# A change to a kernel

A Trainium2 kernel in Tile for eight cores. Each change is traced through the code before it is run; then its result is given, and at the end why.

## The inputs

From the reference program:

~~~python
D_MODEL = 1024
BATCH = 1
SEQ = 1024
DEPTH = 1
MIX_WIDTH = D_MODEL
GLA_WIDTH = MIX_WIDTH // 2
POOL_WIDTH = MIX_WIDTH - GLA_WIDTH
GLA_HEADS = 4
GLA_DV = GLA_WIDTH // GLA_HEADS
GLA_DK = GLA_DV // 2
GLA_KEY_WIDTH = GLA_HEADS * GLA_DK
GLA_GATE_RANK = 16
GLA_TAU = 16.0
GLA_CHUNK = 64
POOL_WINDOWS = (2, 4, 8, 16)
POOL_GROUPS = len(POOL_WINDOWS)
POOL_GROUP_WIDTH = POOL_WIDTH // POOL_GROUPS
PEER_HEADS = 8
PEER_NKEYS = 128
PEER_EXPERTS = PEER_NKEYS * PEER_NKEYS
PEER_QDIM = 256
PEER_HALF = PEER_QDIM // 2
PEER_TOPK = 16
PEER_TOKEN_BLOCK = 128
N_MOD = 6
EPS = 1e-6
IN_SIZES = (GLA_KEY_WIDTH, GLA_KEY_WIDTH, GLA_WIDTH, GLA_WIDTH, GLA_GATE_RANK, GLA_GATE_RANK, POOL_WIDTH)
IN_COLS = sum(IN_SIZES)
IN_SPLITS = tuple(int(s) for s in np.cumsum(IN_SIZES)[:-1])
kernel_name = "hybrid_gla_pool_peer_encoder_layer"
_drawn_inputs = setup_float32
def setup_float32(seed: int = 0) -> dict:
    key = jax.random.key(0)
    ks = jax.random.split(key, 24)
    L, D = DEPTH, D_MODEL
    f32 = jnp.float32
    def nrm(k, shape, scale):
        return jax.random.normal(k, shape, f32) * scale
    def gain(k, shape):
        return 1.0 + 0.01 * jax.random.normal(k, shape, f32)
    return {
        "x": jax.random.normal(ks[0], (BATCH, SEQ, D), f32),
        "c": jax.random.normal(ks[1], (BATCH, D), f32),
        "w_mod": nrm(ks[2], (L, D, N_MOD * D), 0.5 * D ** -0.5),
        "b_mod": nrm(ks[3], (L, N_MOD * D), 0.01),
        "g_pre_mix": gain(ks[4], (L, D)),
        "g_post_mix": gain(ks[5], (L, D)),
        "w_in": nrm(ks[6], (L, D, IN_COLS), D ** -0.5),
        "w_alpha_f": nrm(ks[7], (L, GLA_GATE_RANK, GLA_KEY_WIDTH), GLA_GATE_RANK ** -0.5),
        "b_alpha_f": nrm(ks[8], (L, GLA_KEY_WIDTH), 0.01),
        "w_alpha_b": nrm(ks[9], (L, GLA_GATE_RANK, GLA_KEY_WIDTH), GLA_GATE_RANK ** -0.5),
        "b_alpha_b": nrm(ks[10], (L, GLA_KEY_WIDTH), 0.01),
        "g_gla_head": gain(ks[11], (L, GLA_WIDTH)),
        "w_pool": nrm(ks[12], (L, POOL_GROUPS, POOL_GROUP_WIDTH, POOL_GROUP_WIDTH), POOL_GROUP_WIDTH ** -0.5),
        "pool_scale": gain(ks[13], (L, POOL_WIDTH)),
        "w_out": nrm(ks[14], (L, MIX_WIDTH, D), MIX_WIDTH ** -0.5),
        "g_pre_ffn": gain(ks[15], (L, D)),
        "g_post_ffn": gain(ks[16], (L, D)),
        "w_peer_q": nrm(ks[17], (L, D, PEER_HEADS * PEER_QDIM), D ** -0.5),
        "peer_sub_keys": nrm(ks[18], (L, PEER_HEADS, 2, PEER_NKEYS, PEER_HALF), PEER_HALF ** -0.5),
        "peer_u": nrm(ks[19], (L, PEER_EXPERTS, D), D ** -0.5),
        "peer_v": nrm(ks[20], (L, PEER_EXPERTS, D), PEER_HEADS ** -0.5),
    }
def setup_float32(seed=0):
    import zlib
    import numpy as np
    out = dict(_drawn_inputs(seed))
    spreads = {}
    factors = {'g_pre_mix': 2.835,
     'g_post_mix': 3.119,
     'b_alpha_f': 7.443,
     'b_alpha_b': 6.528,
     'g_gla_head': 4.303,
     'pool_scale': 3.539,
     'g_post_ffn': 8.0}
    for name, (base, spread) in spreads.items():
        noise = np.random.default_rng([zlib.crc32(name.encode()), seed]).standard_normal(out[name].shape)
        drawn = base * np.exp(spread * noise) if base else spread * noise
        out[name] = jnp.asarray(drawn.astype(out[name].dtype))
    for name, factor in factors.items():
        out[name] = (out[name] * factor).astype(out[name].dtype)
    return out
def setup_inputs():
    return {k: jnp.asarray(v).astype(jnp.bfloat16) for k, v in setup_float32(0).items()}
~~~

## The kernel

This version passes the check below. Parts that the changes do not touch are left out, as marked.

~~~python
import numpy as np
import concourse.bass as bass
from concourse import mybir
from concourse.kernels.custom_comms.mesh import (
    tile_mesh_allgather_device,
    tile_mesh_alltoall_device,
    tile_mesh_reducescatter_device,
)
A = mybir.AluOpType
AF = mybir.ActivationFunctionType
X = mybir.AxisListType.X
BF = mybir.dt.bfloat16
# ... lines 13 to 44 left out
    same = (j // 64) == (i // 64)
# ... lines 46 to 50 left out
def kernel(tc, ins, outs):
    nc = tc.nc
    V, S_, T, P, SY = nc.vector, nc.scalar, nc.tensor, nc.gpsimd, nc.sync
# ... lines 54 to 68 left out
    with tc.sbuf_pool(name="base", bufs=1) as bp, \
            tc.tile_pool(name="dram", bufs=1, space=bass.MemoryType.DRAM) as dp:
        gdr = dp.tile([16, 128], F32, name="gdr")
        zbr = dp.tile([192, 1], F32, name="zbr")
        scr = dp.tile([1, 1], F32, name="scr")
        ident = bp.tile([128, 128], F32, name="ident")
        identb = bp.tile([128, 128], BF, name="identb")
        onesf = bp.tile([128, 128], F32, name="onesf")
        UT = bp.tile([128, 8, 16, 128], BF, name="UT")
        vcol = bp.tile([128, 88], F32, name="vcol")
        mv = bp.tile([128, 48], F32, name="mv")
        xo = bp.tile([128, 1024], BF, name="xo")
        gs2 = bp.tile([128, 8], F32, name="gs2")
        gc = bp.tile([128, 16], F32, name="gc")
# ... lines 83 to 87 left out
        G2 = bp.tile([128, 1024], F32, name="G2")
        G1 = bp.tile([128, 1024], F32, name="G1")
# ... lines 90 to 96 left out
        P.affine_select(out=ident[:], in_=onesf[:], pattern=[[-1, 128]], compare_op=A.is_equal,
                        fill=0.0, base=0, channel_multiplier=1)
        V.tensor_copy(identb[:], ident[:])
        P.iota(iot[:], pattern=[[1, 128]], base=0, channel_multiplier=0)
        ps1_cm = tc.psum_pool(name="ps1", bufs=1)
        ps1 = ps1_cm.__enter__()
        pz_cm = tc.sbuf_pool(name="pz", bufs=1)
        pz = pz_cm.__enter__()
# ... lines 105 to 115 left out
        Wc = pz.tile([128, 8, 352], BF, name="Wc")
        wm2 = pz.tile([128, 4096], BF, name="wm2", tag="wm2")
        wAb = pz.tile([32, 128], BF, name="wAb")
        bab = pz.tile([128, 1], BF, name="bab")
        band = pz.tile([128, 5, 128], F32, name="band")
# ... lines 121 to 123 left out
        def vload(dst, names):
            r0 = 0
            for nm in names:
                n = ins[nm].shape[1] // 128
                SY.dma_start(out=dst[r0:r0 + n, :], in_=ins[nm][0, :].rearrange("(k p) -> k p", p=128))
                r0 += n
        xv = ins["x"][0].rearrange("(q e p) d -> p q e d", e=2, p=128)
        SY.dma_start(out=cT[:], in_=ins["c"][0, :].unsqueeze(1))
        SY.dma_start(out=wm1[:], in_=ins["w_mod"][0][:, 0:2048])
        SY.dma_start(out=xn[0][:], in_=xv[:, 0])
        SY.dma_start(out=Wc[:, :, 320:352], in_=win[:, :, 1536:1568])
        vload(vra, ("g_pre_mix", "b_mod"))
        SY.dma_start(out=wAb[0:16, 0:64], in_=ins["w_alpha_f"][0][:, bass.ds(hd * 64, 64)])
        SY.dma_start(out=wAb[16:32, 64:128], in_=ins["w_alpha_b"][0][:, bass.ds(hd * 64, 64)])
# ... lines 138 to 141 left out
        S_.activation(cth[:], c32[:], AF.Tanh)
        V.scalar_tensor_tensor(c32[:], cth[:], 1.0, c32[:], A.add, A.mult)
        V.tensor_copy(chl[:, 0:1], c32[:])
        V.tensor_tensor(chl[:, 1:2], c32[:], chl[:, 0:1], A.subtract)
        modp = pz.tile([128, 48], F32, name="modp")
        mg1 = pz.tile([128, 8, 16], F32, name="mg1")
        mg2 = bp.tile([128, 8, 32], F32, name="mg2")
        def mod_part(wmt, o, n, dst):
            mps = ps1.tile([128, 512], F32, name="mps", tag="zn", bufs=2)
            for j in range(n):
                T.matmul(mps[:, 2 * j:2 * j + 2], wmt[:, j * 128:(j + 1) * 128], chl[:], start=True, stop=True)
            V.tensor_reduce(modp[:, o:o + n], mps[:, 0:2 * n].rearrange("p (j t) -> p j t", t=2), X, A.add)
            tile_mesh_allgather_device(tc, dst[:], modp[:, o:o + n], "R p f -> S p R f", replica_groups=RG, stream=nxt())
        def mod_sum(src, o, n):
            V.tensor_reduce(mv[:, o:o + n], src[:].rearrange("p R f -> p f R"), X, A.add)
            V.tensor_tensor(mv[:, o:o + n], mv[:, o:o + n], vcol[:, 8 + o:8 + o + n], A.add)
        mod_part(wm1, 0, 16, mg1)
        SY.dma_start(out=scr[:], in_=modp[0:1, 0:1])
        xT = pz.tile([128, 8, 1024], BF, name="xT", tag="xT")
        ssx = pz.tile([128, 8], F32, name="ssx")
        junk = pz.tile([128, 1024], BF, name="junk", tag="jk")
        def x_tile(i, before=None):
            tp = ps1.tile([128, 1024], BF, name="tp", tag="tp", bufs=2)
            xi = xn[i // 2][:, i % 2, :]
            for k in range(8):
                T.transpose(tp[:, k * 128:(k + 1) * 128], xi[:, k * 128:(k + 1) * 128], identb[:])
            S_.activation(junk[:], xi, AF.Square, accum_out=ssx[:, i:i + 1])
            if before:
                before()
            V.tensor_copy(xT[:, :, i * 128:(i + 1) * 128], tp[:].rearrange("p (k t) -> p k t", k=8))
        SY.dma_start(out=xn[1][:], in_=xv[:, 1])
        SY.dma_start(out=xn[2][:], in_=xv[:, 2])
        SY.dma_start(out=xn[3][:], in_=xv[:, 3])
        SY.dma_start(out=Wc[:, :, 0:64], in_=win[:, :, bass.ds(hd * 64, 64)])
        SY.dma_start(out=Wc[:, :, 64:128], in_=win[:, :, bass.ds(hd * 64 + 256, 64)])
        SY.dma_start(out=Wc[:, :, 128:192], in_=win[:, :, bass.ds(pid * 64 + 512, 64)])
        SY.dma_start(out=Wc[:, :, 192:256], in_=win[:, :, bass.ds(pid * 64 + 1024, 64)])
        SY.dma_start(out=Wc[:, :, 256:320], in_=win[:, :, bass.ds(pid * 64 + 1568, 64)])
        SY.dma_start(out=bab[0:64, :], in_=ins["b_alpha_f"][0, bass.ds(hd * 64, 64)].unsqueeze(1))
        SY.dma_start(out=bab[64:128, :], in_=ins["b_alpha_b"][0, bass.ds(hd * 64, 64)].unsqueeze(1))
        SY.dma_start(out=glac[:], in_=glac_d[:, :])
        vload(vrb, ("g_post_mix", "g_pre_ffn", "g_post_ffn", "g_gla_head", "pool_scale"))
        SY.dma_start(out=wm2[:], in_=ins["w_mod"][0][:, 2048:6144])
        SY.dma_start(out=band[:], in_=bands_d[bass.ds(hd, 1), :, :, :].rearrange("o p a b -> (o p) a b"))
        SY.dma_start(out=xo[:], in_=ins["x"][0, bass.ds(pid * 128, 128), :])
        gsc = pz.tile([128, 8], F32, name="gsc")
# ... lines 188 to 190 left out
        W2 = pz.tile([128, 8, 2, 320], BF, name="W2")
        wA4 = pz.tile([128, 128], BF, name="wA4")
        wA = pz.tile([32, 128], F32, name="wA")
        aHL = pz.tile([128, 1024], BF, name="aHL", tag="waT")
        rstdN = pz.tile([128, 8], F32, name="rstdN")
        rbc = pz.tile([128, 1024], F32, name="rbc")
        u = [ps1.tile([64, 512], F32, name=f"u{hf}", tag=f"A{hf}", bufs=1) for hf in range(2)]
        g = [None, None]
        def u_mm(hf):
            for k in range(8):
                T.matmul(u[hf][:], Wa[:, k].rearrange("p a b -> p (a b)"), xT[:, k, hf * 512:(hf + 1) * 512],
                         start=k == 0, stop=k == 7)
        def a_hi(hf):
            S_.activation(aHL[0:64, hf * 512:(hf + 1) * 512], u[hf][:], AF.Copy)
        def a_lo(hf):
            sl = slice(hf * 512, (hf + 1) * 512)
            V.tensor_tensor(aHL[64:128, sl], u[hf][:], aHL[0:64, sl], A.subtract)
        def g_mm(hf):
            g[hf] = ps1.tile([128, 512], F32, name="g", tag="tp", bufs=2)
            T.matmul(g[hf][:], wA4[:], aHL[:, hf * 512:(hf + 1) * 512], start=True, stop=True)
        def rstd_x(hf):
            c = slice(hf * 4, hf * 4 + 4)
            V.tensor_scalar(rstdN[:, c], ssx[:, c], 1.0 / 1024, EPS, A.mult, A.add)
            P.tensor_tensor(rstdN[:, c], rstdN[:, c], nh[:, c], A.pow)
        def rb_mm(hf):
            rb = ps1.tile([128, 512], F32, name="rb", tag="zn", bufs=2)
            for i in range(4):
                T.matmul(rb[:, i * 128:(i + 1) * 128], rstdN[:, hf * 4 + i:hf * 4 + i + 1].to_broadcast([128, 128]), ident[:],
                         start=True, stop=True)
            S_.activation(rbc[:, hf * 512:(hf + 1) * 512], rb[:], AF.Copy)
        x_tile(0)
        x_tile(1)
        vps = ps1.tile([128, 1024], BF, name="vps", tag="tp", bufs=2)
        T.transpose(vps[:, 0:56], vra[:], identb[0:56, 0:56])
        V.tensor_copy(vcol[:, 0:56], vps[:, 0:56])
        wps = ps1.tile([128, 512], F32, name="wps", tag="zn", bufs=2)
        for _ in range(5):
            T.matmul(wps[:], identb[:], xT[:, 0:4, 0:128], start=True, stop=True)
# ... lines 229 to 231 left out
        mod_sum(mg1, 0, 16)
        V.scalar_tensor_tensor(gsc[:], mv[:, 8:16], 1.0, vcol[:, 0:8], A.add, A.mult)
        V.tensor_tensor(Waf[:], Wc[:, :, 320:352], gsc[:].unsqueeze(2).to_broadcast([128, 8, 32]), A.mult)
        V.tensor_copy(Wa[:, :, 0, :], Waf[:])
        V.tensor_tensor(Wa[:, :, 1, :], Waf[:], Wa[:, :, 0, :], A.subtract)
        x_tile(2)
        x_tile(3, before=lambda: rstd_x(0))
        V.tensor_copy(shl[:, :, 0], mv[:, 0:8])
        V.tensor_tensor(shl[:, :, 1], mv[:, 0:8], shl[:, :, 0], A.subtract)
        x_tile(4)
        x_tile(5)
        u_mm(0)
        x_tile(6)
        x_tile(7, before=lambda: rstd_x(1))
        a_hi(0)
        a_lo(0)
        rb_mm(0)
        u_mm(1)
        for k in range(8):
            if k < 4:
                P.tensor_scalar(W2[:, k, 0, 0:128], Wc[:, k, 0:128], gsc[:, k:k + 1], None, A.mult)
            else:
                S_.activation(W2[:, k, 0, 0:128], Wc[:, k, 0:128], AF.Copy, scale=gsc[:, k:k + 1])
            V.scalar_tensor_tensor(W2[:, k, 1, 0:128], Wc[:, k, 0:128], gsc[:, k:k + 1], W2[:, k, 0, 0:128], A.mult, A.subtract)
        a_hi(1)
        a_lo(1)
        rb_mm(1)
        g_mm(0)
        warm = pz.tile([128, 1], F32, name="warm")
        S_.activation(warm[:], nh[:, 0:1], AF.Softplus)
        zs_ = ps1.tile([128, 512], F32, name="zs_", tag="zn", bufs=2)
        for o, p, c0, c1 in ((0, 32, 320, 352), (2, 128, 0, 128), (4, 128, 128, 256), (6, 64, 256, 320)):
            for k in range(8):
                T.matmul(zs_[0:p, o:o + 2], Wc[:, k, c0:c1], shl[:, k, :], start=k == 0, stop=k == 7)
        za = pz.tile([32, 1], F32, name="za")
        zqd = pz.tile([128, 1], F32, name="zqd")
        zkd = pz.tile([128, 1], F32, name="zkd")
        zvd = pz.tile([128, 2], F32, name="zvd")
        ZB = pz.tile([128, 192], F32, name="ZB")
        V.tensor_reduce(za[:], zs_[0:32, 0:2], X, A.add)
        for o in (0, 64):
            V.tensor_reduce(zqd[o:o + 64, :], zs_[0:64, 2:4], X, A.add)
            V.tensor_reduce(zkd[o:o + 64, :], zs_[64:128, 2:4], X, A.add)
        V.tensor_reduce(zvd[:, 0:1], zs_[:, 4:6], X, A.add)
        V.tensor_reduce(zvd[0:64, 1:2], zs_[0:64, 6:8], X, A.add)
        SY.dma_start(out=zbr[0:128, :], in_=zvd[:, 0:1])
        SY.dma_start(out=zbr[128:192, :], in_=zvd[0:64, 1:2])
        SY.dma_start(out=ZB[:], in_=zbr[:, :].rearrange("a b -> b a").to_broadcast([128, 192]))
        g_mm(1)
        nba = pz.tile([128, 1], F32, name="nba")
        pa_cm.__exit__(None, None, None)
        pw_cm = tc.sbuf_pool(name="pw", bufs=1, side="right", reuse_waits="tile")
        pw = pw_cm.__enter__()
        wout = pw.tile([128, 8, 1024], BF, name="wout")
        wpool = pw.tile([128, 4, 128], BF, name="wpool")
        skT = pw.tile([128, 16, 128], BF, name="skT")
        sk = pw.tile([128, 16, 128], BF, name="sk")
        uv = ins["peer_u"][0].rearrange("(j p) d -> p j d", p=128)
        us = [pw.tile([128, 2, 1024], BF, name=f"us{n}") for n in range(4)]
        def u_load(j2):
            SY.dma_start(out=us[j2][:], in_=uv[:, 2 * j2:2 * j2 + 2, :])
        for j2 in range(4):
            u_load(j2)
        SY.dma_start(out=wpool[:], in_=ins["w_pool"][0].rearrange("g c d -> c g d"))
        SY.dma_start(out=sk[:], in_=ins["peer_sub_keys"][0].rearrange("h s n d -> n (h s) d"))
        for q in range(2):
            SY.dma_start(out=wout[:, 4 * q:4 * q + 4, :],
                         in_=ins["w_out"][0].rearrange("(k p) n -> p k n", p=128)[:, 4 * q:4 * q + 4, :])
        units = [16, 17] + list(range(16))
        turn = [0]
        def u_units(n, eng=None):
            for _ in range(n):
                if not units:
                    return
                j = units.pop(0)
                tp = ps1.tile([128, 1024], BF, name="tp", tag="tp", bufs=2)
                src = us[j // 2][:, j % 2, :] if j < 16 else sk[:, (j - 16) * 8:(j - 16) * 8 + 8, :].rearrange("p a b -> p (a b)")
                for k in range(8):
                    T.transpose(tp[:, k * 128:(k + 1) * 128], src[:, k * 128:(k + 1) * 128], identb[:])
                dst = UT[:, :, j, :] if j < 16 else skT[:, (j - 16) * 8:(j - 16) * 8 + 8, :]
                turn[0] += 1
                if eng == "A" or (eng is None and turn[0] % 2):
                    S_.activation(dst, tp[:].rearrange("p (k t) -> p k t", k=8), AF.Copy)
                else:
                    V.tensor_copy(dst, tp[:].rearrange("p (k t) -> p k t", k=8))
        zu = ps1.tile([128, 512], F32, name="zu", tag="zn", bufs=2)
        T.matmul(zu[:, 0:1], wA[:], za[:], start=True, stop=True)
        V.scalar_tensor_tensor(nba[:], zu[:, 0:1], -1.0, bab[:], A.mult, A.subtract)
        sp = pz.tile([128, 1024], F32, name="sp", tag="g1")
# ... lines 321 to 326 stand in the diff
            S_.activation(sp[:, sl], sp[:, sl], AF.Softplus, scale=-1.0, bias=nba[:, 0:1])
        qk = ps1.tile([128, 1024], F32, name="qk", tag="B", bufs=1)
        def qk_mm(hf, hl, ks=range(8)):
            for k in ks:
                T.matmul(qk[:, hf * 512:(hf + 1) * 512], W2[:, k, hl, 0:128], xT[:, k, hf * 512:(hf + 1) * 512],
# ... lines 332 to 413 stand in the diff
            for i in range(4):
                sl = slice((hf * 4 + i) * 128, (hf * 4 + i + 1) * 128)
                T.matmul(sf[:, i, :], k2[0:64, sl], q2[0:64, sl], start=True, stop=True)
                T.matmul(sb[:, i, :], k2[64:128, sl], q2[64:128, sl], start=True, stop=True)
# ... lines 418 to 468 stand in the diff
        def band_mm(i, m, src, last=False):
            prods = ((0, 0), (0, 1), (1, 0)) if m in (0, 2) else ((0, 0), (0, 1))
            for n, (bh, zh) in enumerate(prods):
                T.matmul(pp[:, i, :], bandb[:, bh, m, :], pzb[:, zh, src, :], start=first[0],
                         stop=last and n == len(prods) - 1)
                first[0] = False
        for i in range(8):
            band_mm(i, 0 if i == 0 else (2 if i == 7 else 1), i)
            if i > 0:
                band_mm(i, 3, i - 1, last=i == 7)
            if i < 7:
# ... lines 480 to 487 stand in the diff
                rows = slice(64 if n == 0 else 0, 64 if n == 15 else 128)
                T.matmul(O[e * 64:e * 64 + 64, i, :], q2[rows, n * 64:n * 64 + 64],
                         Sx[rows, n + 1:n + 1 + 1024 - 15:16], start=False, stop=i == 7)
        S_.activation(osq, O[:], AF.Square)
# ... lines 492 to 497 stand in the diff
        wq = p2.tile([128, 8, 2048], BF, name="wq")
        us += [p2.tile([128, 2, 1024], BF, name=f"us{n}") for n in range(4, 8)]
        wqv = ins["w_peer_q"][0].rearrange("(k p) n -> p k n", p=128)
        SY.dma_start(out=wq[:, 0:1, :], in_=wqv[:, 0:1, :])
        for j2 in range(4, 8):
            u_load(j2)
        for k in range(1, 8):
            SY.dma_start(out=wq[:, k:k + 1, :], in_=wqv[:, k:k + 1, :])
        mh = p2.tile([128, 8, 128], BF, name="mh")
        ml = p2.tile([128, 8, 128], BF, name="ml")
        ph = p2.tile([128, 4, 128], BF, name="ph")
        pl = p2.tile([128, 4, 128], BF, name="pl")
        junk = p2.tile([128, 1024], BF, name="junk2")
        hp = p2.tile([128, 2, 512], F32, name="hp")
        def split(dst, src, scales):
            for f in range(4):
                if f < 2:
                    S_.activation(hp[:, dst, f * 128:(f + 1) * 128], src[0][:, f, :], AF.Copy,
                                  scale=vcol[:, scales + f:scales + f + 1])
                else:
                    V.tensor_scalar(hp[:, dst, f * 128:(f + 1) * 128], src[1][:, f - 2, :],
                                    vcol[:, scales + f:scales + f + 1], None, A.mult)
            d = mh[:, dst * 4:dst * 4 + 4, :].rearrange("p a b -> p (a b)")
            V.tensor_copy(d, hp[:, dst, :])
            V.tensor_tensor(ml[:, dst * 4:dst * 4 + 4, :].rearrange("p a b -> p (a b)"), hp[:, dst, :], d, A.subtract)
        tpl = ps1.tile([128, 4, 128], F32, name="tpl", tag="tp", bufs=2)
        for f in range(4):
            T.transpose(tpl[:, f, :], rcvP[:, 2 * f:2 * f + 2, :].rearrange("p a b -> p (a b)"), ident[:])
        S_.activation(ph[:], tpl[:], AF.Copy)
        V.tensor_tensor(pl[:], tpl[:], ph[:], A.subtract)
        yt = [ps1.tile([128, 2, 128], F32, name="yt", tag="zn", bufs=2) for _ in range(2)]
        for g in range(4):
            T.matmul(yt[g // 2][:, g % 2, :], wpool[:, g, :], ph[:, g, :], start=True, stop=False)
            T.matmul(yt[g // 2][:, g % 2, :], wpool[:, g, :], pl[:, g, :], start=False, stop=True)
        split(1, yt, 84)
        del yt
        u_units(1, "A")
        mx = [ps1.tile([128, 512], F32, name=f"mx{hf}", tag=f"A{hf}", bufs=1) for hf in range(2)]
        def mix(fs, hf, start, stop):
            for hl in range(2):
                for f in fs:
                    T.matmul(mx[hf][:], (mh, ml)[hl][:, f, :], wout[:, f, hf * 512:(hf + 1) * 512],
                             start=start and f == fs[0] and hl == 0, stop=stop and f == fs[-1] and hl == 1)
        mix((4, 5, 6, 7), 0, True, False)
        rsh = p2.tile([128, 4], F32, name="rsh")
        rv = rcvG[:].rearrange("p (h e) f -> p h e f", e=2)
        onN = p2.tile([128, 4, 2, 64], F32, name="onN")
        V.tensor_tensor(rsh[:], rv[:, :, 0, 64], rv[:, :, 1, 64], A.add)
        V.tensor_scalar(rsh[:], rsh[:], 1.0 / 128, EPS, A.mult, A.add)
        P.tensor_tensor(rsh[:], rsh[:], nh[:, 0:4], A.pow)
        V.tensor_tensor(onN[:], rv[:, :, :, 0:64], rsh[:].unsqueeze(2).unsqueeze(3).to_broadcast([128, 4, 2, 64]), A.mult)
        ton = [ps1.tile([128, 2, 128], F32, name="ton", tag="zn", bufs=2) for _ in range(2)]
        for f in range(4):
            T.transpose(ton[f // 2][:, f % 2, :], onN[:, f, :, :].rearrange("p a b -> p (a b)"), ident[:])
        mix((4, 5, 6, 7), 1, True, False)
        split(0, ton, 80)
        del ton
        sm = p2.tile([128, 8], F32, name="sm")
        def rstd(dst, a):
            V.tensor_tensor(dst, sm[:, a:a + 1], sm[:, a + 1:a + 2], A.add)
            V.tensor_scalar(dst, dst, 1.0 / 1024, EPS, A.mult, A.add)
            P.tensor_tensor(dst, dst, nh[:, 0:1], A.pow)
        mg = p2.tile([128, 1024], F32, name="mg")
        for hf in range(2):
            sl = slice(hf * 512, (hf + 1) * 512)
            mix((0, 1, 2, 3), hf, False, True)
            S_.activation(junk[:, sl], mx[hf][:], AF.Square, accum_out=sm[:, hf:hf + 1])
            if hf:
                rstd(sm[:, 2:3], 0)
            V.tensor_tensor(mg[:, sl], mx[hf][:], G1[:, sl], A.mult)
        u_units(2, "A")
        for hf in range(2):
            sl = slice(hf * 512, (hf + 1) * 512)
            V.scalar_tensor_tensor(x1[:, sl], mg[:, sl], sm[:, 2:3], xo[:, sl], A.mult, A.add)
            S_.activation(junk[:, sl], x1[:, sl], AF.Square, accum_out=sm[:, 4 + hf:5 + hf])
        u_units(1, "V")
        rstd(sm[:, 6:7], 4)
        u_units(3, "A")
        h2n = p2.tile([128, 1024], F32, name="h2n")
        h2lo = p2.tile([128, 8, 128], BF, name="h2lo")
        h2f = p2.tile([128, 8, 128], F32, name="h2f")
        th2s = []
        for hf in range(2):
            V.tensor_scalar(h2n[:, hf * 512:(hf + 1) * 512], x1[:, hf * 512:(hf + 1) * 512], sm[:, 6:7], None, A.mult)
            th2 = ps1.tile([128, 4, 128], F32, name="th2", tag="zn", bufs=2)
            for i in range(4):
                T.transpose(th2[:, i, :], h2n[:, (hf * 4 + i) * 128:(hf * 4 + i + 1) * 128], ident[:])
            th2s.append(th2)
            for i in range(4):
                k = hf * 4 + i
                if hf == 0:
                    S_.activation(h2hi[:, k, :], th2[:, i, :], AF.Identity, scale=gs2[:, k:k + 1], bias=mv[:, 24 + k:25 + k])
                else:
                    V.tensor_scalar(h2hi[:, k, :], th2[:, i, :], gs2[:, k:k + 1], mv[:, 24 + k:25 + k], A.mult, A.add)
        tile_mesh_allgather_device(tc, h2a[:].rearrange("p k (R t) -> p k R t", R=8), h2hi[:],
                                   "R p k t -> S p k R t", replica_groups=RG, stream=nxt())
        for hf in range(2):
            for i in range(4):
                k = hf * 4 + i
                if hf == 0:
                    S_.activation(h2f[:, k, :], th2s[hf][:, i, :], AF.Identity, scale=gs2[:, k:k + 1], bias=mv[:, 24 + k:25 + k])
                else:
                    V.tensor_scalar(h2f[:, k, :], th2s[hf][:, i, :], gs2[:, k:k + 1], mv[:, 24 + k:25 + k], A.mult, A.add)
        del th2s, th2
        V.tensor_tensor(h2lo[:], h2f[:], h2hi[:], A.subtract)
        dbg("x1", x1[:]); dbg("h2hi", h2hi[:]); dbg("h2lo", h2lo[:])
        u_units(2, "A")
# ... lines 605 to 607 left out
        def s_mm(g):
            qh, ql = qhl[g]
            spn = ps1.tile([128, 4, 128], F32, name="spn", tag="tp", bufs=2)
# ... lines 611 to 613 left out
            V.scalar_tensor_tensor(sP[:, g * 4:g * 4 + 4, :], spn[:].bitcast(I32), -128,
                                   iot[:, None, :].to_broadcast([128, 4, 128]), A.bitwise_and, A.bitwise_or)
# ... lines 616 to 620 left out
        for g in range(4):
            qp = ps1.tile([128, 4, 128], F32, name="qp", tag="zn", bufs=2)
            for m in range(4):
                for hl, k in [(0, k) for k in range(8)] + ([(1, k) for k in range(8)] if g else []):
                    T.matmul(qp[:, m, :], wq[:, k, (g * 4 + m) * 128:(g * 4 + m + 1) * 128],
                             (h2hi, h2lo)[hl][:, k, :], start=k + hl == 0 and (g > 0 or m == 0), stop=k + hl == 8)
                if g and m == 1:
                    s_mm(g - 1)
                elif g and m % 2 == 0:
                    u_units(1, "A")
# ... lines 631 to 636 left out
            S_.activation(qh[:], qp[:], AF.Copy)
            V.tensor_tensor(ql[:], qp[:], qh[:], A.subtract)
            qhl[g] = (qh, ql)
        u_units(32, "A")
# ... lines 641 to 645 left out
        with tc.sbuf_pool(name="p3", bufs=1, reuse_waits="tile") as p3, tc.psum_pool(name="ps3", bufs=1, reuse_waits="tile") as ps3, \
# ... lines 647 to 657 left out
            def a_blocks(n):
                for _ in range(n):
# ... lines 660 to 666 left out
                    S_.activation(Ag[:, hf * 4:hf * 4 + 4, j, :], pa_[:], AF.Gelu)
            a_blocks(8)
            with tc.sbuf_pool(name="pt", bufs=1, reuse_waits="tile") as pt:
# ... lines 670 to 677 left out
                for dst, src in ((cand, vv), (code, ixf)):
                    o = 0
                    for a, n in ((0, 16), (1, 8), (2, 5), (3, 4), (4, 3), (5, 2), (6, 2), (7, 2)):
                        V.tensor_tensor(dst[:, :, o:o + n], src[:, :, 1, 0:n],
                                        src[:, :, 0, a:a + 1].to_broadcast([128, 8, n]), A.add)
                        o += n
                    V.tensor_tensor(dst[:, :, 42:50], src[:, :, 0, 8:16], src[:, :, 1, 0:1].to_broadcast([128, 8, 8]), A.add)
                c8 = pt.tile([128, 8, 16], F32, name="c8")
                ct = pt.tile([128, 8, 50], F32, name="ct")
                def top16(dst, src):
                    for h in range(8):
                        V.max(dst[:, h, 0:8], src[:, h, :])
                        V.match_replace(ct[:, h, :], dst[:, h, 0:8], src[:, h, :], -3.0e38)
                        V.max(dst[:, h, 8:16], ct[:, h, :])
                pos = pt.tile([128, 50], F32, name="pos")
                posk = pt.tile([128, 50], F32, name="posk")
                P.iota(pos[:], pattern=[[-1, 50]], base=63, channel_multiplier=0, allow_small_or_imprecise_dtypes=True)
                V.tensor_scalar(posk[:], pos[:], 16384.0, None, A.mult)
                V.tensor_tensor(code[:], code[:], posk[:, None, :].to_broadcast([128, 8, 50]), A.add)
# ... lines 697 to 699 left out
                V.tensor_tensor(ex[:], cand[:], c1[:].to_broadcast([128, 8, 50]), A.subtract)
                S_.activation(ex[:], ex[:], AF.Exp)
# ... lines 702 to 704 left out
                V.tensor_tensor(msk[:], cand[:], c8[:, :, 15:16].to_broadcast([128, 8, 50]), A.is_ge)
                V.tensor_tensor(code[:], code[:], msk[:], A.mult)
                V.scalar_tensor_tensor(ex[:], ex[:], 0.5, pos[:, None, :].to_broadcast([128, 8, 50]), A.mult, A.add)
# ... lines 708 to 723 left out
                V.tensor_tensor(kg[:], kg[:], pf[:], A.subtract)
                zs = pt.tile([128, 8], F32, name="zs")
                V.tensor_reduce(zs[:], kg[:], X, A.add)
                V.reciprocal(zs[:], zs[:])
                V.tensor_tensor(i12[:, 2, :].rearrange("p (a b) -> p a b", b=16), kg[:],
                                zs[:].unsqueeze(2).to_broadcast([128, 8, 16]), A.mult)
# ... lines 730 to 738 left out
            with tc.sbuf_pool(name="pe", bufs=1, reuse_waits="tile") as pe:
                Gr = [pe.tile([128, 8, 16, 32], BF, name=f"Gr{n}") for n in range(NP)]
                def c_mul(pn, hf, jh):
                    sel = (slice(None), slice(hf * 4, hf * 4 + 4), slice(jh * 8, jh * 8 + 8))
                    a = Ag[sel + (slice(pn * 32, pn * 32 + 32),)]
                    V.tensor_tensor(a, a, Gr[pn][sel], A.mult)
                with tc.sbuf_pool(name="pg", bufs=1, reuse_waits="tile") as pg:
                    io3 = pg.tile([128, 128, CH], BF, name="io3")
                    P.iota(io3[:], pattern=[[1, 128], [0, CH]], base=0, channel_multiplier=0,
                           allow_small_or_imprecise_dtypes=True)
                    for pn in range(NP):
# ... lines 750 to 753 left out
                        for q in range(32 // CH):
# ... lines 755 to 758 left out
                            V.tensor_tensor(E1[:], io3[:], i1T[:, None, t0:t0 + CH].to_broadcast(bsh), A.is_equal)
                            V.tensor_tensor(E2[:], io3[:], i2T[:, None, t0:t0 + CH].to_broadcast(bsh), A.is_equal)
                            V.tensor_tensor(E2[:], E2[:], gT[:, None, t0:t0 + CH].to_broadcast(bsh), A.mult)
                            for b in range(CH // 4):
# ... lines 763 to 770 left out
                                S_.activation(Gs[:].rearrange("p s j t -> p (s j) t")[:, :, tt:tt + 4],
                                              gq[:].rearrange("p t e -> p e t"), AF.Copy)
# ... lines 773 to 782 left out
                with tc.sbuf_pool(name="py", bufs=1, reuse_waits="tile") as py:
                    ob = py.tile([128, 1024], BF, name="ob")
                    sm2 = py.tile([128, 4], F32, name="sm2")
                    jk = py.tile([128, 1024], BF, name="jk")
# ... lines 787 to 797 left out
                    for t in range(16):
                        SY.dma_start(out=G2t[t * 4:t * 4 + 4, :], in_=gdr[8:16, :].rearrange("(a e) d -> a (e d)", e=2))
# ... lines 800 to 808 left out
                    def b_piece(c, q, after=None, then=None):
# ... lines 810 to 814 left out
                        for a in range(nd):
# ... lines 816 to 821 left out
                            S_.activation(Y[:, :, a, :] if c < 3 else Yt[:, :, :, a], ypv, AF.Copy)
# ... lines 823 to 826 left out
                    def tree(c, q):
# ... lines 828 to 831 left out
                        V.tensor_tensor(r4[:, :, 0:w], f[:, 0:4], f[:, 4:8], A.add)
                        V.tensor_tensor(r4[:, 0:2, 0:w], r4[:, 0:2, 0:w], r4[:, 2:4, 0:w], A.add)
                        V.tensor_tensor(rb[:, 0:w], r4[:, 0, 0:w], r4[:, 1, 0:w], A.add)
# ... lines 835 to 850 left out
                    def finish(c):
                        t0, n = CHK[c]
                        ts = slice(t0, t0 + n)
                        for dq in range(2):
                            sl = slice(dq * 512, (dq + 1) * 512)
                            S_.activation(jk[ts, sl], y2[dq][ts], AF.Square, accum_out=sm2[ts, dq:dq + 1])
                            V.tensor_tensor(yg[ts, sl], y2[dq][ts], G2[ts, sl], A.mult)
                        V.tensor_tensor(sm2[ts, 2:3], sm2[ts, 0:1], sm2[ts, 1:2], A.add)
                        S_.activation(sm2[ts, 3:4], sm2[ts, 2:3], AF.Sqrt, scale=1.0 / 1024, bias=epst[ts, 0:1])
                        V.reciprocal(sm2[ts, 3:4], sm2[ts, 3:4])
                        V.scalar_tensor_tensor(ob[ts], yg[ts], sm2[ts, 3:4], x1[ts], A.mult, A.add)
                    def send(c):
                        t0, n = CHK[c]
                        ts = slice(t0, t0 + n)
# ... lines 865 to 868 left out
                    S_.activation(sm2[:, 0:1], epst[:], AF.Sqrt)
# ... lines 870 to 887 left out
                    S_.activation(jk[0:64, 0:256], y3[0:64], AF.Square, accum_out=sm2[0:64, 3:4])
                    T.matmul(sq[:], blk[:], sm2[0:64, 3:4], start=True, stop=True)
                    V.tensor_tensor(ygt[:], y3[0:64], G2t[:], A.mult)
                    S_.activation(sm2[0:64, 2:3], sq[:], AF.Sqrt, bias=epst[0:64, 0:1])
                    ot = py.tile([64, 8, 256], BF, name="ot")
                    with tc.collective(replica_groups=RG, shared_outs=[ot[:]], sems=1, stream=nxt()) as cc:
                        (recv,) = cc.sems
                        V.reciprocal(sm2[0:64, 2:3], sm2[0:64, 2:3])
                        V.scalar_tensor_tensor(obt[:], ygt[:], sm2[0:64, 2:3], x1t[:], A.mult, A.add)
# ... lines 897 to 899 left out
~~~

## The check

Each version is built for the chip and then run in the instruction-level simulator with its race detector on. The run must end, and the outputs must be finite and agree with the reference within bounds. A version can fail by a data race, a semaphore race, a deadlock, NaN or inf, wrong values, a read of memory that it has not written, or a refusal by the build. The simulator fills memory that was never written with NaN and refuses most reads of bytes that still belong to an earlier tile. Tile gives a tile its slot at its first write; tiles of one tag take their slots in the order in which the code first writes them, while other ready work may be reordered; a deadlock over slots is found when the kernel is built. The race detector takes semaphore waits and drains, with what follows from them, as order. Queue order serves between TensorE's matmuls and transposes, except in the row-tile case below; on another engine it does not order a compute instruction's write after an earlier compute instruction's read, whatever the distance. It also counts as data races, when nothing orders them, two engines on one PSUM bank and 32-partition quadrant, reads included; two matmuls from different row tiles of one tiling mode into one bank and quadrant; and two Pool instructions in which different Q7 cores both read or both write the same 16 partitions, the cores being counted from each operand's start partition. A wait on an engine's compute instruction covers its earlier compute instructions. Most reads of SBUF or PSUM bytes last written under another tensor's name are refused, padding included.

## Change 1, to the kernel above

~~~diff
--- before.py
+++ after.py
@@ -321,6 +321,14 @@
         Bc = pz.tile([128, 1024], F32, name="Bc", tag="Bc")
         eb = pz.tile([128, 1032], F32, name="eb", tag="g2")
         enb = pz.tile([128, 1024], F32, name="enb", tag="g3")
+        w2t = pz.tile([128, 2, 192], F32, name="w2t", tag="jk")
+        def w2_hi(ks):
+            for k in ks:
+                S_.activation(W2[:, k, 0, 128:320], Wc[:, k, 128:320], AF.Copy, scale=gsc[:, k:k + 1])
+                if k < 6:
+                    P.tensor_scalar(w2t[:, k % 2, :], Wc[:, k, 128:320], gsc[:, k:k + 1], None, A.mult)
+                    P.tensor_tensor(W2[:, k, 1, 128:320], w2t[:, k % 2, :], W2[:, k, 0, 128:320], A.subtract)
+        w2_hi(range(3))
         for hf in range(2):
             sl = slice(hf * 512, (hf + 1) * 512)
             V.tensor_tensor(sp[:, sl], g[hf][:], rbc[:, sl], A.mult)
@@ -332,82 +340,96 @@
                          start=k + hl == 0, stop=k + hl == 8)
         qk_mm(0, 0)
         qk_mm(0, 1)
-        for k in range(8):
-            S_.activation(W2[:, k, 0, 128:320], Wc[:, k, 128:320], AF.Copy, scale=gsc[:, k:k + 1])
+        w2_hi(range(3, 8))
         for hf in range(2):
             sl = slice(hf * 512, (hf + 1) * 512)
             V.tensor_tensor_scan(Bc[0:64, sl], glac[0:64, 256:768], sp[0:64, sl], 0.0, A.mult, A.add)
             V.tensor_tensor_scan(Bc[64:128, sl][:, ::-1], glac[64:128, 256:768], sp[64:128, sl][:, ::-1], 0.0, A.mult, A.add)
-            if hf == 0:
-                mod_part(wm2, 16, 32, mg2)
-        for k in range(8):
+        for k in range(6, 8):
             V.scalar_tensor_tensor(W2[:, k, 1, 128:320], Wc[:, k, 128:320], gsc[:, k:k + 1], W2[:, k, 0, 128:320],
                                    A.mult, A.subtract)
+        mod_part(wm2, 16, 32, mg2)
         S_.activation(eb[:, 0:1024], Bc[:], AF.Exp, scale=-1.0 / 16)
         S_.activation(enb[:], Bc[:], AF.Exp, scale=1.0 / 16)
         vpb = ps1.tile([128, 1024], BF, name="vpb", tag="tp", bufs=2)
         T.transpose(vpb[:, 0:32], vrb[:], identb[0:32, 0:32])
         qk_mm(1, 0)
         qk_mm(1, 1)
-        zN = pz.tile([128, 8, 192], F32, name="zN")
-        def z_tile(i):
-            zn = ps1.tile([128, 512], F32, name="zn", tag="zn", bufs=2)
-            for k in range(8):
-                for hl in range(2):
-                    T.matmul(zn[:, 0:192], xT[:, k, i * 128:(i + 1) * 128], W2[:, k, hl, 128:320],
-                             start=k + hl == 0, stop=k + hl == 8)
-            if i < 6:
-                S_.activation(zN[:, i, :], zn[:, 0:192], AF.Copy, scale=rstdN[:, i:i + 1])
-                P.tensor_tensor(zN[:, i, :], zN[:, i, :], ZB[:], A.add)
-            else:
-                V.scalar_tensor_tensor(zN[:, i, :], zn[:, 0:192], rstdN[:, i:i + 1], ZB[:], A.mult, A.add)
         q2 = pz.tile([128, 1024], F32, name="q2")
         k2 = pz.tile([128, 1024], F32, name="k2")
         gam = pz.tile([128, 16], F32, name="gam")
         gz = pz.tile([128, 16], F32, name="gz")
-        for dst, o in ((k2, 64), (q2, 0)):
-            for hf in range(2):
-                sl = slice(hf * 512, (hf + 1) * 512)
-                V.tensor_tensor(dst[o:o + 64, sl], qk[o:o + 64, sl], rbc[o:o + 64, sl], A.mult)
-        z_tile(0)
-        S_.activation(k2[0:64, :], k2[64:128, :], AF.Copy)
-        z_tile(1)
-        S_.activation(q2[64:128, :], q2[0:64, :], AF.Copy)
-        z_tile(2)
-        ebv = eb[:, 0:1024].rearrange("p (n c) -> p n c", c=64)
-        V.tensor_copy(gam[0:64, :], ebv[0:64, :, 63])
-        V.tensor_copy(gam[64:128, :], ebv[64:128, :, 0])
-        V.tensor_copy(gz[:], gam[:])
-        V.memset(gz[0:64, 0:1], 0.0)
-        V.memset(gz[64:128, 15:16], 0.0)
-        V.scalar_tensor_tensor(k2[:], k2[:], zkd[:, 0:1], enb[:], A.add, A.mult)
-        ke = pz.tile([128, 1024], F32, name="ke", tag="g1")
-        V.tensor_tensor(ke[:].rearrange("p (n c) -> p n c", c=64), k2[:].rearrange("p (n c) -> p n c", c=64),
-                        gam[:].unsqueeze(2).to_broadcast([128, 16, 64]), A.mult)
-        V.scalar_tensor_tensor(q2[:], q2[:], zqd[:, 0:1], eb[:, 0:1024], A.add, A.mult)
-        V.tensor_copy(vcol[:, 56:88], vpb[:, 0:32])
-        mod_sum(mg2, 16, 32)
-        V.tensor_tensor(gc[:, 0:8], mv[:, 16:24], vcol[:, 56:64], A.mult)
-        V.tensor_tensor(gc[:, 8:16], mv[:, 40:48], vcol[:, 72:80], A.mult)
-        V.scalar_tensor_tensor(gs2[:], mv[:, 32:40], 1.0, vcol[:, 64:72], A.add, A.mult)
+        gz3 = pz.tile([128, 64, 16], F32, name="gz3", tag="g1")
+        for hf in range(2):
+            sl = slice(hf * 512, (hf + 1) * 512)
+            V.tensor_tensor(k2[64:128, sl], qk[64:128, sl], rbc[64:128, sl], A.mult)
+            V.tensor_tensor(q2[0:64, sl], qk[0:64, sl], rbc[0:64, sl], A.mult)
+            S_.activation(k2[0:64, sl], k2[64:128, sl], AF.Copy)
+            S_.activation(q2[64:128, sl], q2[0:64, sl], AF.Copy)
+            if hf == 0:
+                ebv = eb[:, 0:1024].rearrange("p (n c) -> p n c", c=64)
+                V.tensor_copy(gam[0:64, :], ebv[0:64, :, 63])
+                V.tensor_copy(gam[64:128, :], ebv[64:128, :, 0])
+                V.tensor_copy(gz[:], gam[:])
+                V.memset(gz[0:64, 0:1], 0.0)
+                V.memset(gz[64:128, 15:16], 0.0)
+            V.scalar_tensor_tensor(k2[:, sl], k2[:, sl], zkd[:, 0:1], enb[:, sl], A.add, A.mult)
+            V.scalar_tensor_tensor(q2[:, sl], q2[:, sl], zqd[:, 0:1], eb[:, sl], A.add, A.mult)
+        S_.activation(gz3[:], gz[:, None, :].to_broadcast([128, 64, 16]), AF.Copy)
+        zN = pz.tile([128, 8, 192], F32, name="zN")
         keN = pz.tile([128, 8, 128], F32, name="keN", tag="Bc")
-        for hf in range(2):
+        pzb = pz.tile([128, 2, 8, 64], BF, name="pzb", tag="waT")
+        bandb = pz.tile([128, 2, 5, 128], BF, name="bandb", tag="Wu")
+        def z_cols(c0, hf):
+            zn = ps1.tile([128, 8, 64], F32, name="zn", tag="zn", bufs=2)
+            for i in range(4):
+                for k in range(8):
+                    for hl in range(2):
+                        T.matmul(zn[:, i, :], xT[:, k, (hf * 4 + i) * 128:(hf * 4 + i + 1) * 128],
+                                 W2[:, k, hl, 128 + c0:192 + c0], start=k + hl == 0, stop=k + hl == 8)
+            for i in range(4):
+                t = hf * 4 + i
+                if c0 == 0:
+                    V.scalar_tensor_tensor(zN[:, t, 0:64], zn[:, i, :], rstdN[:, t:t + 1], ZB[:, 0:64], A.mult, A.add)
+                else:
+                    S_.activation(zN[:, t, c0:c0 + 64], zn[:, i, :], AF.Copy, scale=rstdN[:, t:t + 1])
+            if c0:
+                hs = slice(hf * 4, hf * 4 + 4)
+                P.tensor_tensor(zN[:, hs, c0:c0 + 64], zN[:, hs, c0:c0 + 64],
+                                ZB[:, None, c0:c0 + 64].to_broadcast([128, 4, 64]), A.add)
+            if c0 == 128:
+                S_.activation(pzb[:, 0, hs], zN[:, hs, 128:192], AF.Copy)
+                P.tensor_tensor(pzb[:, 1, hs], zN[:, hs, 128:192], pzb[:, 0, hs], A.subtract)
+        def k_nat(hf):
             kp = ps1.tile([128, 512], F32, name="kp", tag="tp", bufs=2)
             for i in range(4):
-                T.transpose(kp[:, i * 128:(i + 1) * 128], ke[:, (hf * 4 + i) * 128:(hf * 4 + i + 1) * 128], ident[:])
+                T.transpose(kp[:, i * 128:(i + 1) * 128], k2[:, (hf * 4 + i) * 128:(hf * 4 + i + 1) * 128], ident[:])
             S_.activation(keN[:, hf * 4:hf * 4 + 4, :].rearrange("p a b -> p (a b)"), kp[:], AF.Copy, scale=0.125)
-        u_units(1, "A")
-        z_tile(3)
-        bandb = pz.tile([128, 2, 5, 128], BF, name="bandb", tag="Wu")
-        pzb = pz.tile([128, 2, 8, 64], BF, name="pzb", tag="waT")
-        P.tensor_copy(bandb[:, 0], band[:])
-        P.tensor_tensor(bandb[:, 1], band[:], bandb[:, 0], A.subtract)
-        z_tile(4)
+        z_cols(0, 0)
+        k_nat(0)
+        z_cols(0, 1)
+        k_nat(1)
         Ust = pz.tile([128, 1024], F32, name="Ust", tag="g3")
-        U2 = ps1.tile([128, 2, 8, 64], F32, name="U2", tag="B", bufs=1)
-        U2b = [ps1.tile([128, 2, 64], F32, name=f"U2b{e}", tag=f"A{e}", bufs=1) for e in range(2)]
         GS = pz.tile([128, 2, 8, 128], F32, name="GS", tag="wm2")
         sc, t2 = GS[:, 0], GS[:, 1]
+        U2 = ps1.tile([128, 2, 512], F32, name="U2", tag="B", bufs=1)
+        U2b = [ps1.tile([128, 512], F32, name=f"U2b{e}", tag=f"A{e}", bufs=1) for e in range(2)]
+        Us4 = Ust[:].rearrange("p (v i e) -> p v i e", i=8, e=2)
+        gm = gam[:].rearrange("p (i e) -> p i e", e=2)
+        for hf in range(2):
+            for i in range(4):
+                for e in range(2):
+                    o = e * 64
+                    T.matmul((U2[:, e] if hf == 0 else U2b[e][:])[:, i * 64:(i + 1) * 64], keN[o:o + 64, hf * 4 + i, :],
+                             zN[o:o + 64, hf * 4 + i, 0:64], start=True, stop=True)
+            for e in range(2):
+                V.tensor_tensor(Us4[:, :, hf * 4:hf * 4 + 4, e],
+                                (U2[:, e] if hf == 0 else U2b[e][:])[:, 0:256].rearrange("p (i v) -> p v i", v=64),
+                                gm[:, hf * 4:hf * 4 + 4, e].unsqueeze(1).to_broadcast([128, 64, 4]), A.mult)
+        Sx = pz.tile([128, 1032], F32, name="Sx", tag="g2")
+        gzf = gz3[:].rearrange("p v n -> p (v n)")
+        V.tensor_tensor_scan(Sx[0:64, 2:1026], gzf[0:64, :], Ust[0:64, :], 0.0, A.mult, A.add)
+        V.tensor_tensor_scan(Sx[64:128, 0:1024][:, ::-1], gzf[64:128, ::-1], Ust[64:128, ::-1], 0.0, A.mult, A.add)
         def scores(hf):
             sf = ps1.tile([128, 4, 128], F32, name="sf", tag="tp", bufs=2)
             sb = ps1.tile([128, 4, 128], F32, name="sb", tag="tp", bufs=2)
@@ -418,51 +440,19 @@
             hs = slice(hf * 4, hf * 4 + 4)
             V.tensor_tensor(sc[:, hs, :], sf[:], glac[:, None, 0:128].to_broadcast([128, 4, 128]), A.mult)
             V.tensor_tensor(t2[:, hs, :], sb[:], glac[:, None, 128:256].to_broadcast([128, 4, 128]), A.mult)
-        def u2_mm(i):
-            for e in range(2):
-                o = e * 64
-                T.matmul(U2[:, e, i, :] if i < 6 else U2b[e][:, i - 6, :], keN[o:o + 64, i, :], zN[o:o + 64, i, 0:64], start=True, stop=True)
+        P.tensor_copy(bandb[:, 0], band[:])
+        P.tensor_tensor(bandb[:, 1], band[:], bandb[:, 0], A.subtract)
+        z_cols(128, 0)
+        z_cols(128, 1)
         scores(0)
-        for i in range(4):
-            u2_mm(i)
-        gt = ps1.tile([128, 512], F32, name="gt", tag="tp", bufs=2)
-        T.transpose(gt[0:16, 0:128], gc[:], ident[:])
-        gct = pz.tile([16, 128], F32, name="gct", tag="jk")
-        S_.activation(gct[:], gt[0:16, 0:128], AF.Copy)
-        SY.dma_start(out=gdr[:], in_=gct[:])
-        SY.dma_start(out=G1[:], in_=gdr[0:8, :].flatten().unsqueeze(0).to_broadcast([128, 1024]))
-        SY.dma_start(out=G2[:], in_=gdr[8:16, :].flatten().unsqueeze(0).to_broadcast([128, 1024]))
-        u_units(1, "A")
-        z_tile(5)
-        u2_mm(4)
-        u_units(1, "A")
-        z_tile(6)
+        z_cols(64, 0)
+        z_cols(64, 1)
         scores(1)
-        u2_mm(5)
-        z_tile(7)
-        Us = Ust[:]
-        Uv = U2[:].rearrange("p e i v -> p v i e")
-        Us4 = Us.rearrange("p (v i e) -> p v i e", i=8, e=2)
-        V.tensor_copy(Us4[:, :, 0:6], Uv[:, :, 0:6])
-        u2_mm(6)
-        u2_mm(7)
-        GB = pz.tile([128, 4, 1024], F32, name="GB", tag="xT")
-        Sx = pz.tile([128, 1032], F32, name="Sx", tag="g2")
-        th = GB[:, 2, 0:512].rearrange("p (a b) -> p a b", a=8)
-        osq = GB[:, 2, 512:1024].rearrange("p (a b) -> p a b", a=8)
-        gz3 = GB[:, 3, :].rearrange("p (v n) -> p v n", n=16)
-        S_.activation(gz3, gz[:, None, :].to_broadcast([128, 64, 16]), AF.Copy)
-        gzf = GB[:, 3, :]
-        for e in range(2):
-            V.tensor_copy(Us4[:, :, 6:8, e], U2b[e][:].rearrange("p i v -> p v i"))
-        S_.activation(pzb[:, 0], zN[:, :, 128:192], AF.Copy)
-        P.tensor_tensor(pzb[:, 1], zN[:, :, 128:192], pzb[:, 0], A.subtract)
-        V.tensor_tensor_scan(Sx[0:64, 2:1026], gzf[0:64, :], Us[0:64, :], 0.0, A.mult, A.add)
-        V.tensor_tensor_scan(Sx[64:128, 0:1024][:, ::-1], gzf[64:128, ::-1], Us[64:128, ::-1], 0.0, A.mult, A.add)
-        O = ps1.tile([128, 8, 64], F32, name="O", tag="zn", bufs=2)
-        for i in range(8):
-            T.matmul(O[:, i, :], sc[:, i, :], zN[:, i, 0:64], start=i == 0, stop=False)
-            T.matmul(O[:, i, :], t2[:, i, :], zN[:, i, 0:64], start=False, stop=False)
+        V.tensor_copy(vcol[:, 56:88], vpb[:, 0:32])
+        mod_sum(mg2, 16, 32)
+        V.tensor_tensor(gc[:, 0:8], mv[:, 16:24], vcol[:, 56:64], A.mult)
+        V.tensor_tensor(gc[:, 8:16], mv[:, 40:48], vcol[:, 72:80], A.mult)
+        V.scalar_tensor_tensor(gs2[:], mv[:, 32:40], 1.0, vcol[:, 64:72], A.add, A.mult)
         payP = pz.tile([128, 8, 64], F32, name="payP", tag="jk")
         pp = ps1.tile([128, 8, 64], F32, name="pp", tag="zn", bufs=2)
         first = [True]
@@ -480,8 +470,15 @@
                 band_mm(i, 4, i + 1)
         S_.activation(payP[:], pp[:], AF.Copy)
         tile_mesh_alltoall_device(tc, rcvP[:], payP[:], replica_groups=RG, stream=nxt())
+        GB = pz.tile([128, 1024], F32, name="GB", tag="xT")
+        th = GB[:, 0:512].rearrange("p (a b) -> p a b", a=8)
+        osq = GB[:, 512:1024].rearrange("p (a b) -> p a b", a=8)
         S_.activation(th, zN[:, :, 64:128], AF.Tanh, scale=0.5)
         V.scalar_tensor_tensor(th, th, 1.0, zN[:, :, 64:128], A.add, A.mult)
+        O = ps1.tile([128, 8, 64], F32, name="O", tag="zn", bufs=2)
+        for i in range(8):
+            T.matmul(O[:, i, :], sc[:, i, :], zN[:, i, 0:64], start=i == 0, stop=False)
+            T.matmul(O[:, i, :], t2[:, i, :], zN[:, i, 0:64], start=False, stop=False)
         for i in range(8):
             for e in range(2):
                 n = 2 * i + e
@@ -492,6 +489,14 @@
         V.scalar_tensor_tensor(payG[:, :, 0:64], O[:], 0.5, th, A.mult, A.mult)
         V.tensor_reduce(payG[:, :, 64], osq, X, A.add)
         tile_mesh_alltoall_device(tc, rcvG[:], payG[:], replica_groups=RG, stream=nxt())
+        gt = ps1.tile([128, 512], F32, name="gt", tag="tp", bufs=2)
+        T.transpose(gt[0:16, 0:128], gc[:], ident[:])
+        gct = pz.tile([16, 128], F32, name="gct", tag="gct")
+        S_.activation(gct[:], gt[0:16, 0:128], AF.Copy)
+        SY.dma_start(out=gdr[:], in_=gct[:])
+        SY.dma_start(out=G1[:], in_=gdr[0:8, :].flatten().unsqueeze(0).to_broadcast([128, 1024]))
+        SY.dma_start(out=G2[:], in_=gdr[8:16, :].flatten().unsqueeze(0).to_broadcast([128, 1024]))
+        u_units(4, "A")
         pz_cm.__exit__(None, None, None)
         p2_cm = tc.sbuf_pool(name="p2", bufs=1, reuse_waits="tile")
         p2 = p2_cm.__enter__()
~~~

### Trace

1. The diff, in order.
- Hunk 1: adds `w2t` (pz, tag `jk`, 1536 B per partition) and `w2_hi`. ACT makes `W2[:, k, 0, 128:320]`; Pool makes the low half for k below 6. `w2_hi(range(3))` precedes the `sp` loop.
- Hunk 2a: `w2_hi(range(3, 8))`; V makes low halves for k = 6, 7; `mod_part(wm2, ...)` moves after them.
- Hunk 2b: `q2`/`k2` are finished per 512-column half; `gz3` becomes a tile on tag `g1`; `ke` goes.
- Hunk 2c: `z_tile` becomes `z_cols(c0, hf)` (tag `zn`); `pzb` is filled there; `k_nat` transposes `k2`.
- Hunk 2d: `U2` on `B`, `U2b` on `A0`/`A1`, one 512-column bank per e; `gam` is applied on evacuation into `Ust`; the scans move up.
- Hunks 2 and 3: the `vpb` copy, `mod_sum(mg2)`, `gc` and `gs2` move after `scores(1)`.
- Hunks 3 to 5: `GB` shrinks to `[128, 1024]`; `O` follows `pp`; `gct` gets its own tag; the `gdr` chain moves to the end, with `u_units(4, "A")` behind it.

2. `w2_hi`. k=0: ACT writes the high half; Pool writes `w2t[:, 0, :]`, then subtracts the high half into `W2[:, 0, 1, 128:320]`. k=2 reuses `w2t[:, 0]`; k=5 is the last Pool trip, on `w2t[:, 1]`. Then `range(6, 8)` on V supplies 6 and 7, so all eight low halves exist before `z_cols`. Does the reuse of `w2t[:, 0]` race? Both accesses are tracked accesses of one tile, and Tile emits the waits. Every Pool operand starts at partition 0 and spans 128, so core k touches only its own partitions; the Trainium skill's GPSIMD page makes cross-core reads the case that queue order does not cover. All operands are SBUF. `junk`, the earlier `jk` tile, was last written in `x_tile(7)`; `payP` (2048 B) is first written after the last `w2t` read. Closed.

3. Halved q/k. Trip hf=0: V writes `k2[64:128, 0:512]` and `q2[0:64, 0:512]` from `qk` bank 0; ACT copies the unscaled halves across; V then scales `k2[:, 0:512]` and `q2[:, 0:512]` over all partitions. Can the scaling precede the copy? The copy reads and writes bytes that the scaling overwrites, so the tracked dependences keep code order. `eb` and `enb` are complete before the loop, `gam` reads `eb` at hf=0, and hf=1 covers 512:1024. Closed.

4. `gz3`. Its slot was `sp`'s, 4096 B each; the last `sp` read is in the `Bc` scans. ACT writes all 64×16 elements, and `gzf` flattens them as v*16+n, which is the old layout of `GB[:, 3, :]`. Closed.

5. `z_cols`. For hf=0, i=0: sixteen matmuls into `zn[:, 0, :]`, `start` at k=hl=0 and `stop` at k=7, hl=1. Then i=1 starts in the same bank. Does its start spoil slice 0? The skill's PSUM page says `first_mm` clears bits of the bank, not data; group 0 is already complete, so its sum stands. Columns 256 to 511 are never read. c0 = 0, 64, 128 read `W2` columns 128:192, 192:256, 256:320, giving `zN` 0:64, 64:128, 128:192 as `z_tile` did. Each bank is evacuated by one engine only: V for c0=0, ACT otherwise. Pool adds `ZB` in SBUF. `hs` is set under `if c0:`, so it exists for c0=128; both halves of `pzb` are filled for t 0..3 and 4..7 before `band_mm`. Closed.

6. Moving `gam`. The old code scaled each 64-token chunk of `k2` by `gam[p, n]` before the transpose. Is scaling afterwards equal? U's output partition is the key row p, and each matmul sums tokens of one chunk, so `gam[p, 2i+e]` is a common factor. `gm[:, hf*4:hf*4+4, e]` picks n = 2i+e, and `Us4[:, v, i, e]` is column v*16+2i+e. The 0.125 remains in `keN`. Relative error per row is unaffected in fp32. Values agree.

7. U banks. hf=0: e=0 (rows 0:64) writes `U2[:, 0]`, bank 0; e=1 (rows 64:128) writes bank 1. hf=1 uses `U2b[0]` and `U2b[1]`. Do two row tiles share a bank? No: e selects the bank in both halves. Four slices of 64 fill 0:256, exactly what V reads; each V operand pair has one PSUM input. `qk`, `u0` and `u1` are done before these tags are reused.

8. Scans and slots. `Ust` gets 64×4×2 elements per half, hence all 1024 before the scans. `Sx` takes `eb`'s slot after `q2`'s second half, `Ust` takes `enb`'s, `keN` takes `Bc`'s after both exponentials. The last reads of `Sx`: rows 0:64 at n=15 end at column 16+1008 = 1024, inside 2:1026; rows 64:128 at n=14 end at 1023, inside 0:1024. Nothing unwritten is read.

9. Tag `tp`, two slots. The order is `vpb`, `kp`, `kp`, `sf`, `sb`, `sf`, `sb`, `gt`, units. `vpb` is now read by `V.tensor_copy(vcol[:, 56:88], vpb[:, 0:32])` after `scores(1)`. Does `scores(0)` deadlock? With `vpb` in one slot and `sf` in the other, `sb`'s first write needs a slot. In strict code order V would wait for all of `sf`, the TensorE for `sb`'s slot, and the copy would sit behind V's multiply: a cycle.

10. Testing step 9 against the scheduler. The copy needs only the `vpb` transpose, and `vcol[:, 56:88]` has no earlier reader printed; it does not depend on `scores` or on `mod_sum`. It is therefore ready by its data while later `tp` tiles wait. The order of the first writes of one tag is fixed; the copy is not a first write of a `tp` tile. V can run it, `vpb` is released, and `sb` gets its slot. The remaining `sf` matmuls do not depend on `sb` either. No cycle is forced.

11. Hunk 4. `GB` takes the `xT` slot; `th`'s write follows the last `xT` read in `z_cols(64, 1)`. `th` and `osq` fill columns 0:512 and 512:1024, each written before being read. `pp` then `O` follow the last `zn` tiles in tag order; each is one bank. For `pp` the first matmul alone starts, and later slices find clear bits, as printed before.

12. The tail. `gc` is complete before `gt`. `gct` adds 512 B per partition, small growth. `u_units(4)` takes units 16, 17, 0, 1; `us[0]` and `sk` are loaded, and `skT` is complete before `s_mm`. The later printed units meet j at or above 8 only after `us +=`. `G1` is first read in the mix, after its DMA. `GS` takes `wm2`'s slot, 8192 B each, after `mod_part`. The order of the collectives (mg2, payP, payG) is unchanged.

13. Weighing. No printed line gives a race, an unwritten read, a wrong factor or an illegal operand. The riskiest new access is the late `vpb` copy against `scores(0)`; it closes because `V.tensor_copy(vcol[:, 56:88], vpb[:, 0:32])` needs only the transpose and may go ahead. Should the scheduler hold it back, the result would be a deadlock at build. The forecast is a pass, with that as the residual risk.

Verdict before the run: it passes the check (chance of passing: 74 in 100).

### Result

The version deadlocked.

~~~text
concourse.bass_interp.DeadlockException: Deadlock detected!
Tile sb_947 (needed by I-949, InstMatmult from kernel.py::439) is waiting for a slot of tag 'tp' of pool 'ps1' (bufs=2); all of that tag's slots are held by sf_946, vpb_577.
If the tiles on a line above must be live at the same time, raise bufs= for their tag or give some of them another tag.
Core 0, ins I-950, InstMatmult from kernel.py::438 deadlocked waiting for instruction I-949, InstMatmult from kernel.py::439 to start in instruction I-950
Core 0, ins I-951, InstMatmult from kernel.py::439 deadlocked waiting for instruction I-949, InstMatmult from kernel.py::439 to start in instruction I-951
Core 0, ins I-951, InstMatmult from kernel.py::439 deadlocked waiting for instruction I-950, InstMatmult from kernel.py::438 to start in instruction I-951
Core 0, ins I-952, InstMatmult from kernel.py::438 deadlocked waiting for instruction I-951, InstMatmult from kernel.py::439 to start in instruction I-952
Core 0, ins I-952, InstMatmult from kernel.py::438 deadlocked waiting for instruction I-950, InstMatmult from kernel.py::438 to start in instruction I-952
Core 0, ins I-953, InstMatmult from kernel.py::439 deadlocked waiting for instruction I-949, InstMatmult from kernel.py::439 to start in instruction I-953
Core 0, ins I-953, InstMatmult from kernel.py::439 deadlocked waiting for instruction I-952, InstMatmult from kernel.py::438 to start in instruction I-953
Core 0, ins I-954, InstMatmult from kernel.py::438 deadlocked waiting for instruction I-952, InstMatmult from kernel.py::438 to start in instruction I-954
Core 0, ins I-954, InstMatmult from kernel.py::438 deadlocked waiting for instruction I-953, InstMatmult from kernels/tile_own_4
~~~

## Trying a fix

Step 9 names this cycle: `vpb_577` and `sf_946` hold both `tp` slots, so `sb_947`, first written by I-949 on line 439, gets none. The copy that frees `vpb` must be issued before `scores(0)`; placing it after the `gz3` copy keeps the rest of the move.

~~~diff
--- before.py
+++ after.py
@@ -377,4 +377,5 @@
             V.scalar_tensor_tensor(q2[:, sl], q2[:, sl], zqd[:, 0:1], eb[:, sl], A.add, A.mult)
         S_.activation(gz3[:], gz[:, None, :].to_broadcast([128, 64, 16]), AF.Copy)
+        V.tensor_copy(vcol[:, 56:88], vpb[:, 0:32])
         zN = pz.tile([128, 8, 192], F32, name="zN")
         keN = pz.tile([128, 8, 128], F32, name="keN", tag="Bc")
@@ -449,5 +450,4 @@
         z_cols(64, 1)
         scores(1)
-        V.tensor_copy(vcol[:, 56:88], vpb[:, 0:32])
         mod_sum(mg2, 16, 32)
         V.tensor_tensor(gc[:, 0:8], mv[:, 16:24], vcol[:, 56:64], A.mult)
~~~

The copy needs only the `vpb` transpose and now precedes both `kp` tiles, so `sf` and `sb` can hold the two `tp` slots and are freed by their own multiplies. Nothing rewrites `vcol[:, 56:88]` before `gc` and `gs2` read it. No space is added. The remaining risk is a fault that the deadlock hid, in the new bank layout, the tag reuse or the values; the recounted slots and indices show none. Chance of passing: 85 in 100.

The patched version passed the check.

The run confirms that reading `vpb` before the `kp` tiles and `scores(0)` lets the build order the kernel, and that the values then agree; the patched version was not run on a chip. The patch cures the fault for the check and gives up one line of the change, the later place of the copy. Other printed places between the `vpb` transpose and `scores(0)` would also put the read ahead of the pair; no run shown here tried one of those.

## Why change 1 failed

The deciding rules are two: from the check's text, a tile takes its slot at its first write, and tiles of one tag are first written in code order; and `tc.manual_schedule`, under which these lines stand, makes each listed engine, VectorE among them, issue its instructions in the order written. `scores(0)` needs two `tp` slots at once, so with VectorE held to the written order no earlier tile of that tag may still await a VectorE reader written behind it. Before change 1 the copy stood ahead of the `kp` loop and of `scores(0)`, and that protected these lines.

On a chip. The build stops while the instructions are being ordered, so no program exists and nothing reaches a chip.

The trace in hindsight. Step 9 found the exact cycle, and step 10 dismissed it. It claimed "V can run it, `vpb` is released, and `sb` gets its slot", but these lines stand under `tc.manual_schedule` with VectorE among its engines, so the permission ("other ready work may be reordered") does not let the scheduler lift the copy over VectorE work written earlier. The message does not show why the copy was not brought forward.

Step 10's other support, "The remaining `sf` matmuls do not depend on `sb` either", holds for data only and does not break the cycle: in the message I-950, an `sf` matmul, still waits for I-949 to start. The printed loop alternates `T.matmul(sf[:, i, :], ...)` with `T.matmul(sb[:, i, :], ...)`, so in code order only one `sf` matmul precedes the first write of `sb`.

Step 13 named this place as the riskiest but rested the pass on the same claim. The patched version moves only that copy, and it passed.

To carry over. When a change moves the last reader of a pooled tile later, count that tag's live tiles in code order up to the new place. Where `tc.manual_schedule` lists the reader's engine, do not rely on the scheduler to lift the reader over earlier work that itself waits for the tag's slots.
